# A change to a kernel

A Trainium2 kernel in Tile. Each change is traced through the code before it is run; then its result is given, and at the end why.

## The inputs

From the reference program:

~~~python
D_MODEL = 2048
BATCH = 1
SEQ = 256
DEPTH = 1
N_META = 16
POOL_WIDTH = D_MODEL // 2
POOL_WINDOWS = (2, 4, 8, 16)
N_POOL_GROUPS = len(POOL_WINDOWS)
POOL_GROUP_DIM = POOL_WIDTH // N_POOL_GROUPS
CONV_WIDTH = D_MODEL // 2
CONV_KERNEL = 31
D_FF = 4 * D_MODEL
IN_COLS = POOL_WIDTH + 2 * CONV_WIDTH + 2 * D_MODEL
RMS_EPS = 1e-6
LN_EPS = 1e-5
kernel_name = "hybrid_pool_conformer_gated_block"
_drawn_inputs = setup_inputs
def setup_inputs(seed: int = 0) -> dict:
    key = jax.random.key(seed)
    ks = jax.random.split(key, 24)
    f32 = jnp.float32
    n = lambda k, shape, s: jax.random.normal(k, shape, f32) * s
    gain = lambda k, shape: 1.0 + 0.05 * jax.random.normal(k, shape, f32)
    return {
        "x": jax.random.normal(ks[0], (BATCH, SEQ, D_MODEL), f32),
        "meta": n(ks[1], (N_META, D_MODEL), 1.0),
        "g_pre_mix": gain(ks[2], (DEPTH, D_MODEL)),
        "w_in": n(ks[3], (DEPTH, D_MODEL, IN_COLS), D_MODEL ** -0.5),
        "w_pool_grp": n(ks[4], (DEPTH, N_POOL_GROUPS, POOL_GROUP_DIM, POOL_GROUP_DIM), POOL_GROUP_DIM ** -0.5),
        "pool_scale": gain(ks[5], (DEPTH, POOL_WIDTH)),
        "w_pool_out": n(ks[6], (DEPTH, POOL_WIDTH, D_MODEL), POOL_WIDTH ** -0.5),
        "w_dw": n(ks[7], (DEPTH, CONV_KERNEL, CONV_WIDTH), CONV_KERNEL ** -0.5),
        "b_dw": n(ks[8], (DEPTH, CONV_WIDTH), 0.02),
        "conv_ln_g": gain(ks[9], (DEPTH, CONV_WIDTH)),
        "conv_ln_b": n(ks[10], (DEPTH, CONV_WIDTH), 0.02),
        "w_conv_out": n(ks[11], (DEPTH, CONV_WIDTH, D_MODEL), CONV_WIDTH ** -0.5),
        "w_o": n(ks[12], (DEPTH, D_MODEL, D_MODEL), D_MODEL ** -0.5),
        "g_post_mix": gain(ks[13], (DEPTH, D_MODEL)),
        "g_pre_mlp": gain(ks[14], (DEPTH, D_MODEL)),
        "w_up": n(ks[15], (DEPTH, D_MODEL, D_FF), D_MODEL ** -0.5),
        "w_down": n(ks[16], (DEPTH, D_FF, D_MODEL), D_FF ** -0.5),
        "g_post_mlp": gain(ks[17], (DEPTH, D_MODEL)),
    }
def setup_inputs(seed=0):
    import zlib
    import numpy as np
    out = dict(_drawn_inputs(seed))
    spreads = {}
    factors = {'b_dw': 3.682, 'conv_ln_b': 6.905}
    for name, (base, spread) in spreads.items():
        noise = np.random.default_rng([zlib.crc32(name.encode()), seed]).standard_normal(out[name].shape)
        drawn = base * np.exp(spread * noise) if base else spread * noise
        out[name] = __import__('jax').numpy.asarray(drawn.astype(out[name].dtype))
    for name, factor in factors.items():
        out[name] = (out[name] * factor).astype(out[name].dtype)
    return out
~~~

## The kernel

This version passes the check below. Parts that the changes do not touch are left out, as marked.

~~~python
from contextlib import ExitStack
import concourse.bass as bass
import concourse.tile as tile
from concourse import mybir
from concourse.masks import make_identity
from concourse._compat import with_exitstack
F32 = mybir.dt.float32
F32R = mybir.dt.float32r
I32 = mybir.dt.int32
AF = mybir.ActivationFunctionType
ALU = mybir.AluOpType
PSUM = bass.MemoryType.PSUM
P = 128
CK = 4
CW = 512
# ... lines 16 to 27 left out
        before = set()
# ... lines 29 to 44 left out
        after = [[] for _ in range(n)]
        for i, (_, _, _, before, _) in enumerate(self.work):
# ... lines 47 to 96 left out
def hybrid_block(ctx: ExitStack, tc: tile.TileContext, ins: dict, out: bass.AP):
# ... lines 98 to 101 left out
    M = meta.shape[0]
    L = M + T
    NT = T // P
    KD = D // P
    KM = 13
    w_in = ins["w_in"][0]
    w_grp = ins["w_pool_grp"][0]
    NG, GD, _ = w_grp.shape
    w_pool_out = ins["w_pool_out"][0]
    w_conv_out = ins["w_conv_out"][0]
    w_o = ins["w_o"][0]
    w_up = ins["w_up"][0]
    w_down = ins["w_down"][0]
    w_dw = ins["w_dw"][0]
    TAPS, CC = w_dw.shape
    PW = NG * GD
    KP = PW // P
    KC = CC // P
    FF = w_up.shape[1]
    PAD = TAPS - 1 - M
    assert PAD >= 0 and KP == KC == 8
    const = ctx.enter_context(tc.tile_pool(name="const", bufs=1))
    big = ctx.enter_context(tc.tile_pool(name="big", bufs=1))
    raws = ctx.enter_context(tc.tile_pool(name="raws", bufs=3))
    parts = ctx.enter_context(tc.tile_pool(name="parts", bufs=1))
    tmp = ctx.enter_context(tc.tile_pool(name="tmp", bufs=2))
    dram = ctx.enter_context(tc.tile_pool(name="dram", bufs=1, space=bass.MemoryType.DRAM))
    psA = ctx.enter_context(tc.tile_pool(name="psA", bufs=6, space=PSUM))
    psB = ctx.enter_context(tc.tile_pool(name="psB", bufs=2, space=PSUM))
    def f32(ap):
        return ap.bitcast(F32)
    def acc_tile(name):
        return psA.tile([P, CW], F32, tag="acc", name=name)
    def misc_tile(name):
        return psB.tile([P, CW], F32, tag="misc", name=name)
    ctx.enter_context(tc.manual_schedule())
    pending = []
    late = []
    LATER = (0, None)
    FETCH = (0, late)
    credit = {"us": 0.0}
    def flush(n=0):
        while len(late) > n:
            late.pop(0)()
    def drain(us=None):
        credit["us"] += us or 0.0
        while pending and (us is None or credit["us"] >= pending[0][0]):
            cost, f = pending[0]
            if f is late and late:
                if us is not None:
                    break
                flush()
            pending.pop(0)
            if callable(f):
                f()
                if us is not None:
                    credit["us"] -= cost
            elif f is None and us is not None:
                break
        credit["us"] = min(credit["us"], pending[0][0]) if pending else 0.0
    def columns(w, k0, nk, c0, shape=(CK, CW)):
        ck, cw = shape
        return [(w[(k0 + kc) * P:(k0 + kc + ck) * P, c0:c0 + cw]
                 .rearrange("(k p) c -> p k c", p=P), shape) for kc in range(0, nk, ck)]
    NB = D // CW
    G0 = PW + 2 * CC
    HALF = (2 * CK, CW // 2)
    HALF_CW = CW // 2
    w_vg = w_in[:, PW:PW + 2 * CC].rearrange("(k p) (h c) -> p k h c", p=P, h=2)[:, :, :, :HALF_CW]
    stream = [(w_vg[:, k:k + CK], (CK, CW)) for k in range(0, KD, CK)]
    FIRST = len(stream)
    for h in range(1, CC // HALF_CW):
        for c0 in (PW, PW + CC):
            stream += columns(w_in, 0, KD, c0 + h * HALF_CW, HALF)
    for h in range(PW // HALF_CW):
        stream += columns(w_in, 0, KD, h * HALF_CW, HALF)
    standing_chunks = set()
    for n in range(2 * D // CW):
        stream += columns(w_in, 0, KD, G0 + n * CW)
    stream.append((w_grp.rearrange("g (k p) c -> p (g k) c", p=P), (NG * GD // P, GD)))
# ... lines 182 to 188 stand in the diff
    standing_chunks.update(range(len(stream), len(stream) + NB + 2))
    stream += columns(w_up, 0, KD, 0)
    stream += columns(w_up, 0, KD, CW, HALF)
    opened = []
    at = {"n": 0, "parts": 0}
    LINE = 16
    KEYS = [f"{tag}{b}" for tag in ("lo", "hi") for b in range(3)]
    ready = {}
    def part_room(key, name):
        return parts.tile([P, CK * CW + 3 * LINE], F32R, tag=key, name=name)
    for key in KEYS:
        ready[key] = part_room(key, f"{key[:2]}_{key[2]}")
    def part_tile(tag, n, standing=False):
        key = f"{tag}{n % 3}"
        room = ready.pop(key) if key in ready else part_room(key, f"{tag}_{n}")
        place = 2 if standing and tag == "hi" else 1
        shift = (place - 1 - 3 * KEYS.index(key)) % 4 * LINE
        return room[:, shift:shift + CK * CW]
    def open_chunk(loads=None):
        n = at["n"]
        at["n"] += 1
        src, (rows, width) = stream[n]
        raw = raws.tile([P, CK * CW], F32, tag="raw", name=f"raw_{n}")
        hi, lo = (part_tile(tag, at["parts"], n in standing_chunks) for tag in ("hi", "lo"))
        at["parts"] += 1
        flat, (raw, hi, lo) = raw, (t.rearrange("p (k c) -> p k c", k=rows) for t in (raw, hi, lo))
        if n < FIRST:
            dst = raw.rearrange("p k (h c) -> p k h c", h=2)
            for load in loads or [(slice(i, i + 2), BOTH, nc.sync) for i in range(0, rows, 2)]:
                if callable(load):
                    load()
                    continue
                sl, halves_, queue = load
                for k in range(sl.start, sl.stop):
                    queue.dma_start(dst[:, k, halves_], src[:, k, halves_])
        else:
            nc.sync.dma_start(raw, src)
        pieces = rows if n < FIRST else 4 if n == FIRST else 1
        k = rows // pieces
        def high(sl, cs):
            nc.scalar.copy(hi[:, sl, cs], raw[:, sl, cs])
        def low(sl, cs):
            nc.vector.tensor_sub(lo[:, sl, cs], raw[:, sl, cs], f32(hi[:, sl, cs]))
        def piece(i, cs):
            def f():
                sl = slice(i * k, (i + 1) * k)
                high(sl, cs)
                low(sl, cs)
            return f
        todo = [piece(i, slice(0, width)) for i in range(pieces)]
        if n == 0:
            todo[:1] = [piece(0, slice(h * HALF_CW, (h + 1) * HALF_CW)) for h in range(2)]
        opened.append((hi, lo, todo, flat))
    def split_pieces(c):
        while opened[c][2]:
            opened[c][2].pop(0)()
    def fetch(ahead=2):
        for c in range(ahead + 1):
            if c == len(opened) and at["n"] < len(stream):
                open_chunk()
            if c < len(opened):
                split_pieces(c)
        flush()
        return opened.pop(0)[:2]
    rb = const.tile([P, L], F32, name="rb")
    nc.vector.memset(rb[:, :P], 1.0)
    ident = const.tile([P, P], F32, name="ident")
    make_identity(nc, ident)
    ones = const.tile([P, P], F32R, name="ones")
    nc.vector.tensor_copy(ones, rb[:, :P])
    warm = const.tile([P, 1], F32, name="warm")
    def warm_up(func):
        nc.scalar.activation(warm, f32(ones)[:, 0:1], func)
    const.tile([P, 8], F32, name="shift")
    x_in = big.tile([P, NT, D], F32, tag="k8", bufs=2, name="x_in")
    xv = x.rearrange("(t p) d -> p t d", p=P)
    XB = D // CW
    cols, n_cols = {}, 0
    for name in ("g_pre_mix", "pool_scale", "b_dw", "conv_ln_g", "conv_ln_b", "g_pre_mlp"):
        cols[name] = n_cols
# ... lines 269 to 278 left out
    def rows_to_columns(rows, n, name):
        pv = misc_tile(f"pv_{name}")
# ... lines 281 to 345 left out
    def x_tile(k):
        pt = misc_tile(f"xt_{k}")[:, :T]
# ... lines 348 to 386 left out
    def scale_rows():
        pb = misc_tile("pb")
# ... lines 389 to 527 left out
    def tap_columns():
        rows_to_columns(*other_rows)
        pt = misc_tile("taps_t")
# ... lines 531 to 587 left out
    def sum_items(key, dst, src):
# ... lines 589 to 598 left out
        def across():
            ln[key] = ps = misc_tile(f"cs_{key}")
# ... lines 601 to 639 left out
    after = []
# ... lines 641 to 668 left out
    for g in range(NG):
        for j in range(GK):
            q = g * GK + j
            acc = (acc_tile if q < KP - 2 else misc_tile)(f"acc_grp_{q}")[:, :T]
# ... lines 673 to 714 left out
    def source_o(key):
        return columns(w_o, key[0] * CK, CK, key[1] * CW)[0][0]
# ... lines 717 to 724 left out
    def feature_steps(n, t, mt):
        box = {}
        def turn():
            box["pt"] = pt = misc_tile(f"mt_{n}_{t}").rearrange("p (k c) -> p k c", k=CK)
            for i in range(CK):
                nc.tensor.transpose(pt[:, i, :], mt[:, i * P:(i + 1) * P], ident)
        dst = m[:, n * CK:(n + 1) * CK, :, t * P:(t + 1) * P]
        def high():
            nc.scalar.copy(dst[:, :, 0, :], box["pt"])
        def low():
            nc.vector.tensor_sub(dst[:, :, 1, :], box["pt"], f32(dst[:, :, 0, :]))
            if n < 2:
                nc.scalar.copy(A[:, t, n], box["pt"])
        return turn, high, low
    def mt_of(n, t):
        return mts[:, (n * NT + t) % (CC // CW * 2), :]
    def evac_conv(n):
        def f(t, acc):
            mt = mt_of(n, t)
            nc.vector.tensor_mul(mt, acc, sg[1][:, t, block(n)])
            nc.vector.tensor_add(mt, mt, sg[0][:, t, block(n)])
            blocks.extend(feature_steps(n, t, mt))
        return f
    def s_act_of(k):
        return ln["out"][:, k, :, :]
    A = big.tile([P, NT, 2, CK, P], F32, tag="a", name="A")
    def sums_of_m():
        a11, a12, a21, a22 = (A[:, t, h] for t in range(2) for h in range(2))
        nc.vector.tensor_sub(a11, a11, a21)
        nc.vector.tensor_sub(a21, a21, a22)
        nc.vector.scalar_tensor_tensor(a22, a11, -1.0, a22, op0=ALU.mult, op1=ALU.subtract)
        nc.vector.tensor_add(a12, a12, a22)
    mts = big.tile([P, CC // CW * 2, CW], F32, tag="c", name="mts")
    blocks = []
    for n in range(NB):
        after += blocks + [sums_of_m] * (n == 2)
        blocks.clear()
        project_t(s_act_of, KC, evac_conv(n), f"co{n}")
    og = big.tile([P, NT, D], F32, tag="k8", bufs=2, name="og")
    later = {}
    class Norm:
        def __init__(self, name):
            self.ssq = const.tile([P, NT, NB], F32, name=f"ssq_{name}")
            self.v, self.q, self.r = (const.tile([P, NT, 1], F32, name=f"{n}_{name}")
                                      for n in "vqr")
        def start(self, t, eps=RMS_EPS):
            nc.vector.reduce_sum(self.v[:, t], self.ssq[:, t, :NB - 1], axis=mybir.AxisListType.X)
            nc.vector.tensor_scalar(self.v[:, t], self.v[:, t], 1.0 / D, eps,
                                    op0=ALU.mult, op1=ALU.add)
        def steps(self, t, last=None):
            v, q, r = self.v[:, t], self.q[:, t], self.r[:, t]
            def root():
                nc.vector.scalar_tensor_tensor(v, self.ssq[:, t, NB - 1:] if last is None else last,
                                               1.0 / D, v, op0=ALU.mult, op1=ALU.add)
                nc.scalar.activation(q, v, AF.Sqrt)
            def newton1():
                nc.vector.reciprocal(r, q)
                nc.vector.scalar_tensor_tensor(q, r, v, r, op0=ALU.mult, op1=ALU.mult)
            def newton2():
                nc.vector.tensor_scalar(q, q, -0.5, 1.5, op0=ALU.mult, op1=ALU.add)
                nc.vector.tensor_mul(r, r, q)
            return root, newton1, newton2
        def finish(self, t):
            for f in self.steps(t):
                f()
    norm1 = Norm("mix")
    norm3 = Norm("mlp")
    def square_of(src, norm, t, n, scale=1.0):
        junk = tmp.tile([P, CW], F32, tag="junk", bufs=1, name=f"sq_{norm}_{n}_{t}")
        nc.scalar.activation(junk, src, AF.Square, scale=scale, accum_out=norm[:, t, n:n + 1])
    def last_factor(dst, acc, n):
        nc.vector.tensor_mul(dst, acc, later["g_mix"][:, block(n)])
    def residual(t, n):
        nc.vector.scalar_tensor_tensor(
            h1[:, t, block(n)], og[:, t, block(n)], norm1.r[:, t], h1[:, t, block(n)],
            op0=ALU.mult, op1=ALU.add)
    def m_of(k):
        return m[:, k, :, :]
    plan = Plan()
    HALVES = ("hi", "lo")
    SA1, SA2, SA3, SA4 = ((1, 0), (1, 1), (0, 0), (0, 1))
    B_OF = {"1": (0, 0), "2": (1, 0), "3": (1, 1), "5": (0, 0), "6": (0, 0), "4": (0, 0),
            "7": (1, 1)}
# ... lines 808 to 817 stand in the diff
    room_of[2] = raws.tile([P, CK * CW], F32, tag="raw", name="raw_o2")
    wide_room = big.tile([P, 2, CK * CW], F32, tag="s1", name="raw_o")
    for b in range(2):
# ... lines 821 to 827 stand in the diff
    def block_key(g, n):
        kb, j = B_OF[n]
        return kb, COLS_OF[g] + j
    def raw_key(s):
        if s[0] == "P" and s[1] in "5647":
            return s[1] == "7", "sum"
        return block_key(*s) if s[0] in COLS_OF else (int(s[2]), int(s[1]))
    for e in range(2):
        room_of[5 + e] = early_sums[:, e]
    def room_view(room):
        return room_of[room][:, :CK * CW].rearrange("p (k c) -> p k c", k=CK)
    last_use, wanted = {}, []
    for i, s in enumerate(steps):
        key = raw_key(s)
        last_use[key] = i
        if s[1:] == "6" and s[0] == "P":
            last_use[block_key("P", "3")] = i
        if s[1:] == "4" and s[0] in COLS_OF:
            last_use[block_key(s[0], "2")] = i
        if s == "P6":
            key = block_key("P", "3")
        if key not in wanted and key not in room_at:
            wanted.append(key)
    wanted += [("U", n) for n in range(3)]
    def loads_o():
        while wanted and free_rooms:
            key = wanted[0]
            if key[0] == "U":
                free_rooms.sort()
                if free_rooms[0] > 2:
                    return
                src, (rows, _) = stream[UP0 + key[1]]
            else:
                src, rows = source_o(key), CK
            wanted.pop(0)
            room = room_at[key] = free_rooms.pop(0)
            ahead = room == 2 and "raw2" not in plan.writer
            plan.add("SP", 0.0 if ahead else 3.2, lambda room=room, src=src, rows=rows:
                     nc.sync.dma_start(room_of[room][:, :CK * CW].rearrange(
                         "p (k c) -> p k c", k=rows), src),
                     writes=(f"raw{room}",), late=0.0 if ahead else 2.0)
    def add_second(g, room):
        src = source_o((0, COLS_OF[g] + 1))
        plan.add("POOL", 5.9, lambda: nc.gpsimd.dma_start(room_view(room), src, accum_op=ALU.add),
                 reads=(f"raw{room}",), writes=(f"raw{room}",), late=4.0)
    banks_o = {}
    boxes = {}
    first_p = at["parts"] - 2
    for i in range(2):
        boxes[i] = dict(zip(HALVES, opened[i][:2]))
    opened.clear()
    def split_room(i, room, rows=CK, up=False):
        box, n, q = boxes.setdefault(i, {}), first_p + i, (first_p + i) % 3
        raw = room_of[room][:, :CK * CW]
        def high():
            box["flat"] = part_tile("hi", n, up)
            nc.scalar.copy(box["flat"], raw)
            box["hi"] = box["flat"].rearrange("p (k c) -> p k c", k=rows)
        def low():
            lo = part_tile("lo", n, up)
            nc.vector.tensor_sub(lo, raw, f32(box["flat"]))
            box["lo"] = lo.rearrange("p (k c) -> p k c", k=rows)
        plan.add("ACT", 1.83, high, reads=(f"raw{room}",), writes=(f"hi{q}",))
        plan.add("DVE", 2.22, low, reads=(f"raw{room}", f"hi{q}"), writes=(f"lo{q}",))
    def place_h1():
        later["h1"] = big.tile([P, NT, D], F32, tag="k8", bufs=2, name="h1")
        nc.sync.dma_start(later["h1"], xv)
    def add_rooms(to, room):
        a_, b_ = room_of[to][:, :CK * CW], room_of[room][:, :CK * CW]
        plan.add("DVE", 2.22, lambda: nc.vector.tensor_add(a_, a_, b_),
                 reads=(f"raw{to}", f"raw{room}"), writes=(f"raw{to}",))
    def weights_o(i):
        s = steps[i]
        room = room_at[raw_key(s)]
        g, n = s[0], s[1:]
        if n == "6":
            add_rooms(room, room_at[block_key(g, "3")])
        if n == "4":
            add_rooms(room, room_at[block_key(g, "2")])
        if i >= 2:
            split_room(i, room)
        if s == "R1":
            add_second(g, room)
        if g == "R" and n in ("3", "6") and {g + "3", g + "6"} <= set(steps[:i + 1]):
            add_second(g, room_at[block_key(g, "3")])
        for key, last in last_use.items():
            if last == i and room_at[key] < 5:
                free_rooms.append(room_at[key])
        if i == load_h1:
            plan.add("SP", 6.4, place_h1, writes=("raw5", "raw6"), late=2.0)
        loads_o()
    def forms_o(f):
        dst, src, name = Sf[:, f[0], f[1]], A[:, f[0], f[1]], f"S{f[0]}{f[1]}"
        plan.add("ACT", 0.53, lambda: nc.scalar.copy(dst[:, :, 0, :], src), reads=("A",),
                 writes=(name,))
        plan.add("DVE", 0.62, lambda: nc.vector.tensor_sub(dst[:, :, 1, :], src,
                                                           f32(dst[:, :, 0, :])),
                 reads=("A", name), writes=(name,))
    def multiply(acc, box, form, start, stop, ks=range(CK)):
        for k in ks:
            for n, (a_, w_) in enumerate(((0, "hi"), (0, "lo"), (1, "hi"))):
                nc.tensor.matmul(acc, form(k, a_), box[w_][:, k, :],
                                 start=start and k == 0 and n == 0, stop=stop and k == CK - 1 and n == 2, skip_group_check=True)
# ... lines 931 to 936 stand in the diff
        q = (first_p + i) % 3
        parts_ = [f"hi{q}", f"lo{q}"]
        def add(bank, form, names, start, stop):
            begun.add(bank)
            plan.add("PE", 2.72, lambda: multiply(banks_o[bank], boxes[i], form, start, stop),
                     reads=parts_ + names, writes=(bank,))
        if s[0] == "X":
            n, kb = int(s[1]), int(s[2])
            for t in range(1 if i >= len(steps) - 2 else NT):
                bank = f"c{t}{n}"
# ... lines 947 to 953 stand in the diff
            at_ = FORM_OF[n]
# ... lines 955 to 961 stand in the diff
                     writes=(f"st{j}",))
        for t, c, sign in GIVES_O.get(n, ()):
            def f(name=f"c{t}{COLS_OF[g] + c}", add_=(nc.vector.tensor_add if sign > 0 else
                                                      nc.vector.tensor_sub)):
                add_(banks_o[name], banks_o[name], st)
            gives.append((j, f"c{t}{COLS_OF[g] + c}", lambda f=f, j=j, name=f"c{t}{COLS_OF[g] + c}":
                          plan.add("DVE", 0.62, f, reads=(f"st{j}",), writes=(name,))))
    def new_banks(make, *names):
        for name in names:
            def f(name=name):
                banks_o[name] = make(f"o_{name}")
            plan.add("PE", 0.0, f, writes=(name,) + (("mt0", "mt1") if make is misc_tile else ()))
    def m_last(t):
        f_pe, f_hi, f_lo = feature_steps(NB - 1, t, mt_of(NB - 1, t))
        plan.add("PE", 0.45, f_pe, writes=(f"mt{t}",))
        plan.add("ACT", 0.53, f_hi, reads=(f"mt{t}",), writes=(f"m3{t}",))
        plan.add("DVE", 0.62, f_lo, reads=(f"mt{t}", f"m3{t}"), writes=(f"m3{t}",))
    def load_g_mix():
        later["g_mix"] = g = big.tile([P, D], F32, tag="a", name="g_mix")
        nc.gpsimd.dma_start(g, ins["g_post_mix"].broadcast_to([P, D]))
    def evac_o(n, t, bank):
        plan.add("ACT", 0.65, lambda: square_of(banks_o[bank], norm1.ssq, t, n), reads=(bank,),
                 writes=("junk", f"ssq{t}"))
        plan.add("DVE", 0.62, lambda: last_factor(og[:, t, block(n)], banks_o[bank], n),
                 reads=(bank, "g_mix"), writes=(f"og{t}{n}",))
    new_banks(acc_tile, *(f"c{t}{n}" for n in range(NB - 1) for t in range(NT)))
    loads_o()
    for f in (SA4, SA1, SA2, SA3):
        forms_o(f)
    plan.add("POOL", 3.2, load_g_mix, writes=("A", "g_mix"), late=3.0)
    for i in range(2):
        weights_o(i)
    last_step, made = {}, []
    for i, s in enumerate(steps):
        for n in ((COLS_OF[s[0]], COLS_OF[s[0]] + 1) if s[0] in COLS_OF else (int(s[1]),)):
            last_step[n] = i
    for i, s in enumerate(steps):
# ... lines 999 to 1004 stand in the diff
                plan.add("PE", 0.0, lambda t=t: banks_o.update({f"c{t}3": acc_tile(f"o_c{t}3")}),
                         writes=(f"c{t}3", f"c{t}0"))
        product_o(i)
        for entry in list(gives):
            if entry[1] in begun:
                gives.remove(entry)
                entry[2]()
# ... lines 1012 to 1018 stand in the diff
                    evac_o(n, t, f"c{t}{n}")
        if i == max(last_step[n] for n in range(NB - 1)):
            for t in range(NT):
                plan.add("DVE", 0.4, lambda t=t: norm1.start(t), reads=(f"ssq{t}",),
                         writes=(f"v{t}",))
    assert not gives
    split_room(len(steps), room_at["U", 0], CK, True)
    at["parts"] = first_p + len(steps) + 1
    at["n"] += 3
    early = {}
    def split_early(n, tag, gone):
        raw = room_of[room_at["U", n]][:, :CK * CW]
        def high():
            early[n] = both = big.tile([P, 2, CK * CW], F32R, tag=tag, name=f"parts_up{n}")
            nc.scalar.copy(both[:, 0, :], raw)
        def low():
            nc.vector.tensor_sub(early[n][:, 1, :], raw, f32(early[n][:, 0, :]))
        name = f"raw{room_at['U', n]}"
        plan.add("ACT", 1.83, high, reads=(name,), writes=[f"early{n}"] + gone)
        if n == 2:
            return low
        plan.add("DVE", 2.22, low, reads=(name, f"early{n}"), writes=(f"early{n}",))
    split_early(1, "s0", [f"S{t}{h}" for t in range(2) for h in range(2)])
    late_low = split_early(2, "s1", ["raw3", "raw4"])
    plan.emit()
    h1 = later["h1"]
    last_o = [banks_o["c03"], banks_o["c13"]]
    two = [boxes[len(steps) - 2], boxes[len(steps) - 1]]
    ups = [(boxes[len(steps)]["hi"], boxes[len(steps)]["lo"])]
    ups += [tuple(early[n][:, e, :].rearrange("p (k c) -> p k c", k=CK) for e in range(2))
            for n in (1, 2)]
    u2 = m
    def u2_tiles(t0, n, k0, nk):
        pt = misc_tile(f"ht_{t0}_{k0}").rearrange("p (k c) -> p k c", k=nk)
        for i in range(nk):
            for t in range(n):
                nc.tensor.transpose(pt[:, i, t * P:(t + 1) * P],
                                    h1[:, t0 + t, (k0 + i) * P:(k0 + i + 1) * P], ident)
        sl = slice(t0 * P, (t0 + n) * P)
        def high():
            for i in range(nk):
                nc.scalar.activation(u2[:, k0 + i, 0, sl], pt[:, i, :], AF.Copy,
                                     scale=col("g_pre_mlp", k0 + i))
        def low(i):
            nc.vector.scalar_tensor_tensor(
                u2[:, k0 + i, 1, sl], pt[:, i, :], col("g_pre_mlp", k0 + i),
                f32(u2[:, k0 + i, 0, sl]), op0=ALU.mult, op1=ALU.subtract)
        return high, low
    assert NT == 2 and NB == 4 and CK == 4
    def last_block(t):
        last_factor(og[:, t, block(NB - 1)], last_o[t], NB - 1)
    square_of(last_o[0], norm1.ssq, 0, NB - 1)
    norm1.finish(0)
    for n in range(2):
        residual(0, n)
    last_block(0)
    def both(parts):
        high, low = parts
        high()
        for i in range(CK):
            low(i)
    multiply(last_o[1], two[0], m_block(1, 2), False, False)
    multiply(last_o[1], two[1], m_block(1, 3), False, False, (0, 1))
    both(u2_tiles(0, 1, 0, CK))
    multiply(last_o[1], two[1], m_block(1, 3), False, True, (2, 3))
    square_of(last_o[1], norm1.ssq, 1, NB - 1)
    high, low = u2_tiles(0, 1, CK, CK)
    chain = norm1.steps(1)
    chain[0]()
    high()
    residual(0, 2)
    for i, f in enumerate(chain[1:]):
        f()
        low(i)
    for i in range(len(chain) - 1, CK):
        low(i)
    residual(1, 0)
    accs = acc_tiles("up00")
    def up_high(kc, t):
        for k in range(CK):
# ... lines 1099 to 1143 left out
    F = F_raw[:, :NT * D // 2].rearrange("p (t n c) -> p t n c", t=NT, n=2)
# ... lines 1145 to 1155 left out
    banks["a"] = misc_tile("bank_a")
    banks["b"] = misc_tile("bank_b")
# ... lines 1158 to 1161 left out
    PLAIN = "X3 U0a0+ X1 U0a1+ X4 P1 X2 U0b0+ add:P P5 U0b1+ P3 P6 U1a0+ P7 U1a1+ P2 P4 U1b0+"
    BLOCKS = "P1 U0a0+ U0a1+ P5 U0b0+ P6 add:P U0b1+ P7 P3 P4 Q3 Q1 P2 U1a0+ Q5 U1a1+ Q2 add:Q Q6 Q4 Q7 U1b0+"
# ... lines 1164 to 1173 left out
    RAW_OF = {"P1": "B11", "P5": "B11", "P6": "B11", "P4": "B11", "P3": "B22", "P7": "B12",
              "P2": "B21", "Q1": "X1", "Q5": "X1", "Q6": "X1", "Q4": "X1", "Q3": "X4",
              "Q7": "X3", "Q2": "X2"}
    SUM_FOR = {"P6": ("B11", "B22"), "P4": ("B11", "B21"), "Q6": ("X1", "X4"), "Q4": ("X1", "X2")}
    BRINGS = {"P1": ("B11", "B12"), "Q1": ("X1", "X3"), "add:P": ("B12", "B22"),
# ... lines 1179 to 1182 left out
    def source(what, i):
        if what[0] == "U":
            h, pr, c = int(what[1]), "ab".index(what[2]), int(what[3])
            return columns(w_up, c * HALF[0], HALF[0], i * PF + h * CW + pr * HALF_CW, HALF)[0]
        h, n = AT[what]
        return columns(w_down, (i * 2 + h) * KH, KH, n * CW)[0]
# ... lines 1189 to 1192 left out
    for s, i in steps:
        if s == "R":
            continue
        if m_ >= len(opened):
            if s in SUM_FOR:
                uses.append((m_, "sum", [(r, i) for r in SUM_FOR[s]]))
# ... lines 1199 to 1212 left out
    room_at = {}
    def load(r):
        src, (rows, width) = source(*r)
        room = room_at[r] = free_rooms.pop(0)
# ... lines 1217 to 1224 left out
    slots = [(first_n + m_) % 3 for m_ in range(len(opened))]
# ... lines 1226 to 1228 left out
    wide_from = 1 + products.index("P5")
    oldest = [first_n % 3, (first_n + 1) % 3, (first_n + 2) % 3]
    oldest = oldest[len(opened):] + oldest[:len(opened)]
    before = {}
# ... lines 1233 to 1235 left out
        slot = next(q for q in oldest if q != FOURTH or products[m_][0] != "U")
        oldest.remove(slot)
        oldest.append(slot)
        before[m_] = max((e for e, q in enumerate(slots) if q == slot), default=-1)
        slots.append(slot)
    def part_of(tag, m_, standing):
# ... lines 1242 to 1245 left out
        return later["pair"][:, HALVES.index(tag), :]
# ... lines 1247 to 1260 left out
    def weights(m_):
        while uses and uses[0][0] <= m_:
            done = len(last_use_order) - len(uses)
            at_, what, raws_ = uses.pop(0)
            rooms = [room_at[r] for r in raws_]
            names = [f"raw{r}" for r in rooms]
            if what == "sum":
# ... lines 1268 to 1277 left out
            for r in raws_:
                if last_use[r] == done:
                    free_rooms.append(room_at[r])
# ... lines 1281 to 1435 left out
    FORM = {"P1": (0, A1), "P2": (1, A1), "P3": (1, S4), "P4": (1, A2), "P5": (0, S1),
            "P6": (1, S2), "P7": (0, S3)}
    FORM.update({"Q" + s[1]: f for s, f in FORM.items()})
    BANK = {"P1": "a", "P6": "a", "P7": "a", "P4": "a", "P5": "b", "P3": "b", "P2": "b"}
    BANK.update({"Q1": "a", "Q6": "a", "Q7": "a", "Q5": "b", "Q2": "x00", "Q3": "x10",
                 "Q4": "x01"})
    OPENS = ("P1", "P5", "P2", "Q1", "Q5")
    GIVES = {"P1": (0, 0, 1), "P2": (0, 0, 1), "P3": (0, 1, 1), "P4": (1, 0, 1),
             "P5": (1, 1, 1), "P6": (0, 1, -1), "P7": (1, 1, -1)}
    GIVES_X = {"Q1": [("x00", 1)], "Q6": [("x10", -1)], "Q7": [("x01", 1), ("x11", -1)],
               "Q5": [("x10", 1), ("x11", 1)]}
    given = set()
    def give(s, i):
        t, n, sign = GIVES[s]
        first_ = (t, n) not in given
        given.add((t, n))
        bank, dst, name = banks[BANK[s]], F[:, t, n, :], f"F{2 * t + n}"
        def f():
            if first_:
                nc.vector.tensor_scalar_mul(dst, bank, float(sign))
            else:
                (nc.vector.tensor_add if sign > 0 else nc.vector.tensor_sub)(dst, dst, bank)
        plan.add("DVE", 0.62, f, reads=(BANK[s], name), writes=(name,))
    def give_x(s):
        box = {}
        bank = BANK[s]
        def save():
            box["st"] = tmp.tile([P, CW], F32, tag="junk", bufs=1, name=f"st_{s}")
            nc.scalar.copy(box["st"], banks[bank])
        plan.add("ACT", 0.5, save, reads=(bank,), writes=("junk",))
# ... lines 1466 to 1472 left out
    def product_up(m_, s, i):
        h, pr, c = int(s[1]), "ab".index(s[2]), int(s[3])
# ... lines 1475 to 1597 left out
    for e, cs in enumerate(col_halves):
        plan.add("DVE", 0.35, lambda e=e, cs=cs: nc.vector.tensor_copy(
            banks["ab"[e]][:, cs], banks["x11"][:, cs]), reads=("x11",), writes=("ab"[e],))
# ... lines 1601 to 1627 left out
    for e, cs in enumerate(col_halves):
        for w, s in ends:
            h = AT[s][0]
            plan.add("PE", 1.36, lambda w=w, h=h, e=e, cs=cs: down(
                banks["ab"[e]][:, cs], split_at[w], h, A2, False, h == 1, cs),
                reads=half_names(w) + act_names(h, A2), writes=("ab"[e],))
        def half_done(e=e, cs=cs):
            s_ = banks["ab"[e]][:, cs]
# ... lines 1636 to 1651 left out
        plan.add("DVE", 1.2, half_done, reads=("ab"[e], "v1"),
# ... lines 1653 to 1656 left out
_INS = ["x", "meta", "g_pre_mix", "w_in", "w_pool_grp", "pool_scale", "w_pool_out", "w_dw",
        "b_dw", "conv_ln_g", "conv_ln_b", "w_conv_out", "w_o", "g_post_mix", "g_pre_mlp",
# ... lines 1659 to 1675 left out
~~~

## The check

Each version is built for the chip and then run in the instruction-level simulator with its race detector on. The run must end, and the outputs must be finite and agree with the reference within bounds. A version can fail by a data race, a semaphore race, a deadlock, NaN or inf, wrong values, a read of memory that it has not written, or a refusal by the build. The simulator fills memory that was never written with NaN and refuses most reads of bytes that still belong to an earlier tile. Tile gives a tile its slot at its first write; tiles of one tag take their slots in the order in which the code first writes them, while other ready work may be reordered; a deadlock over slots is found when the kernel is built. The race detector takes semaphore waits and drains, with what follows from them, as order. Queue order serves between TensorE's matmuls and transposes, except in the row-tile case below; on another engine it does not order a compute instruction's write after an earlier compute instruction's read, whatever the distance. It also counts as data races, when nothing orders them, two engines on one PSUM bank and 32-partition quadrant, reads included; two matmuls from different row tiles of one tiling mode into one bank and quadrant; and two Pool instructions in which different Q7 cores both read or both write the same 16 partitions, the cores being counted from each operand's start partition. A wait on an engine's compute instruction covers its earlier compute instructions. Most reads of SBUF or PSUM bytes last written under another tensor's name are refused, padding included.

## Change 1, to the kernel above

~~~diff
--- before.py
+++ after.py
@@ -182,7 +182,7 @@
     for w, nk in ((w_pool_out, KP), (w_conv_out, KC)):
         for n in range(NB):
             stream += columns(w, 0, nk, n * CW)
-    stream += columns(w_o, CK, CK, 0) + columns(w_o, 0, CK, 0)
+    stream += columns(w_o, CK, CK, 0) + columns(w_o, 2 * CK, CK, 0)
     UP0 = len(stream)
     PF = 2 * CW
     NP = FF // PF
@@ -808,10 +808,10 @@
     A_OF = {"1": (0, 0), "2": (0, 1), "4": (1, 1)}
     FORM_OF = {"3": SA4, "5": SA1, "6": SA2, "7": SA3}
     COLS_OF = {"P": 0, "R": 2}
-    INTO = {"1": "a", "6": "a", "7": "a", "4": (1, 0), "2": (0, 0), "3": (0, 1), "5": (1, 1)}
+    INTO = {"4": (1, 0), "2": (0, 0), "3": (0, 1), "5": (1, 1)}
     GIVES_O = {"1": [(0, 0, 1)], "6": [(0, 1, -1)], "7": [(1, 0, 1), (1, 1, -1)],
                "5": [(0, 1, 1)]}
-    STEPS = "P2 P1 X22 P5 P6 P3 X02 X03 P7 P4 H R1 X13 R3 R5 R2 R6 X12 R7 X23 R4 X32 X33"
+    STEPS = "P2 X02 P1 P5 P3 P6 X03 R1 P7 X22 P4 X12 R3 R5 X13 R6 H R2 R7 X23 R4 X32 X33"
     flush()
     assert at["n"] == UP0 and len(opened) == 2
     room_of = {b: opened[b][3] for b in range(2)}
@@ -821,7 +821,7 @@
         room_of[3 + b] = wide_room[:, b, :]
     Sf = big.tile([P, NT, 2, CK, 2, P], F32R, tag="s0", name="forms_o")
     free_rooms = [2, 3, 4]
-    room_at = {(1, 0): 0, (0, 0): 1, (False, "sum"): 5, (True, "sum"): 6}
+    room_at = {(1, 0): 0, (2, 0): 1, (False, "sum"): 5, (True, "sum"): 6}
     steps = STEPS.split()
     load_h1 = steps.index("H")
     steps.remove("H")
@@ -931,6 +931,7 @@
     def m_block(t, kb):
         return lambda k, a_: m[:, kb * CK + k, a_, t * P:(t + 1) * P]
     begun = set()
+    given = [0]
     gives = []
     def product_o(i):
         s = steps[i]
@@ -947,7 +948,7 @@
                 add(bank, m_block(t, kb), [f"m{kb}{t}"], bank not in begun, kb == 3)
             return
         g, n = s
-        bank = INTO[n] if n in "167" else "c%d%d" % (INTO[n][0], COLS_OF[g] + INTO[n][1])
+        bank = "ab"["PR".index(g)] if n in "167" else "c%d%d" % (INTO[n][0], COLS_OF[g] + INTO[n][1])
         if n in A_OF:
             form, names = m_block(*A_OF[n]), []
         else:
@@ -955,7 +956,8 @@
             form, names = (lambda k, a_: Sf[:, at_[0], at_[1], k, a_, :]), [f"S{at_[0]}{at_[1]}"]
         add(bank, form, names, n == "1" or bank not in begun, True)
         if n in GIVES_O:
-            j = int(n == "5")
+            j = given[0] % 2
+            given[0] += 1
             st = og[:, j, block(NB - 1)]
             assert all(j != j_ for j_, _, _ in gives)
             plan.add("ACT", 0.5, lambda: nc.scalar.copy(st, banks_o[bank]), reads=(bank,),
@@ -999,6 +1001,8 @@
         for w in range(max(i, 2), min(i + 3, len(steps))):
             if w not in boxes:
                 weights_o(w)
+        if s == "P1":
+            new_banks(misc_tile, "a", "b")
         if s in ("R3", "R5", "X32", "X33") and "c03" not in made:
             made.append("c03")
             for t in range(NT):
@@ -1012,7 +1016,6 @@
         if i == 0:
             for t in range(NT):
                 m_last(t)
-            new_banks(misc_tile, "a")
         for n in range(NB - 1):
             if last_step[n] == i:
                 for t in range(NT):
~~~

### Trace

1. The hunks, in order.
 - Stream: the second preloaded `w_o` chunk becomes `columns(w_o, 2 * CK, CK, 0)` (rows 1024 to 1535) instead of rows 0 to 511. The shape is the same.
 - Tables: `INTO` loses "1", "6" and "7"; `STEPS` is reordered and H moves.
 - `room_at`: `(0, 0): 1` becomes `(2, 0): 1`.
 - `given = [0]` is a new counter.
 - `bank`: "a" for P and "b" for R (tag `misc`, PSUM).
 - `j`: alternates over the two staging places `og[:, j, block(3)]`.
 - `new_banks(misc_tile, "a", "b")` moves from after step 0 to just before P1.

2. Do the preloaded parts meet the right steps? `boxes[0]` and `boxes[1]` come from `opened`. Step 0 is P2: `B_OF["2"]` = (1, 0), so key (1, 0), rows 512 to 1023, which is the first chunk. Step 1 is X02: key `(int(s[2]), int(s[1]))` = (2, 0), column 0, K block 2, which is the second chunk. Its product uses `m_block(t, 2)`, matching. Column start 0 and shape (CK, CW) are as before, so UP0 is unchanged.

3. Steps after H is removed: 0 P2, 1 X02, 2 P1, 3 P5, 4 P3, 5 P6, 6 X03, 7 R1, 8 P7, 9 X22, 10 P4, 11 X12, 12 R3, 13 R5, 14 X13, 15 R6, 16 R2, 17 R7, 18 X23, 19 R4, 20 X32, 21 X33. There are 22, as before, and `load_h1` = 16. The set is the same: seven P, seven R, eight X. The last two are still X32 and X33, which the tail code finishes for t=1 through `two`.

4. Rooms, by hand. `wanted`: (0,0), (1,1), (3,0), (0,2), (2,2), (2,1), (1,3), (3,1), (1,2), (3,2), (2,3), (3,3), U0 to U2.
 - At the start: (0,0) to room 2, (1,1) to 3, (3,0) to 4.
 - `weights_o(1)` frees room 1: (0,2) to 1.
 - w=2 (P1) splits room 2 and frees it: (2,2) to 2.
 - w=5 (P6) adds room 3 into room 5, splits, frees 3: (2,1) to 3.
 - w=6 frees 4: (1,3) to 4.
 - w=7 (R1) splits 1, then `add_second` into 1.
 - w=9 frees 2: (3,1) to 2.
 - w=10 (P4) adds room 0 into 5, frees 0: (1,2) to 0.
 - w=11 frees 3: (3,2) to 3.
 - w=14 frees 2: (2,3) to 2.
 - w=17 frees 4: (3,3) to 4.
 - w=18 frees 3; the U branch sees 3 > 2 and returns.
 - w=19 (R4) frees 1 and 0: U0 to 0, U1 to 1.
 - w=20 frees 2: U2 to 2.
 Every key is in a room when its weights step looks it up, and all three U chunks land below 3. Room 4 is last read by X33, and `split_early(2, "s1", ["raw3", "raw4"])` names both wide rooms.

5. Do the in-place sums survive the new order? Room 5 serves P5 (3), gains (1,1) for P6 (5), then (1,0) for P4 (10): the old sequence of sums. P3 now precedes P6; it only splits room 3, and `last_use[(1,1)]` is raised to 5. For R: R1 splits (0,2) before the accumulate; R5 (13) reads the sum; R6 (15) adds (1,3). The condition `{R3, R6} <= set(steps[:i + 1])` first holds at 15, so room 4 gains (0,3) after R3's split and R6's add, before R7 (17). R4 (19) adds (1,2), kept until then. The sums hold. How `early_sums` is filled is left out; the printed lines give it no tie to the exchanged chunk.

6. Does P5 or R5 stage a bank that already holds something else? P5 goes to c11; before it only c00, c10 and a are written. R5 goes to c13, made at R3; R3 writes c03, and R7's give into c13 comes at 17. Both stages hold only the product wanted.

7. Staging slots. `given` yields P1 j=0, P5 j=1, P6 j=0, R1 j=1, P7 j=0, R5 j=1, R6 j=0, R7 j=1. Pending gives:
 - P1 to c00: begun, issued at once.
 - P5 to c01 waits until P3 begins it, and is issued at step 4.
 - P6 to c01: at once.
 - R1 to c02 waits, since c02 first begins at X22 (9); meanwhile P7 takes j=0, so the assertion sees 1 against 0.
 - P7 to c10 (begun by X02) and c11 (begun by P5): at once.
 - R5 and R6 to c03, R7 to c12 and c13: at once.
 R5 reuses j=1 after R1's give at 9. The `gives` list ends empty. Could the later `given = set()` spoil the counter? It is in the same function, but `product_o` reads the counter only when called, all before that line.

8. Bank a carries P1 (start), P1+P6, P1+P6+P7, each save reading it by name before the next product writes it. R1 now comes before P7 and would have cleared a shared bank; it uses b, where R1, R6 and R7 run in that order. Gives are Vector writes, which by the Trainium skill's PSUM page leave the `has_written` bits alone; every receiving bank was begun by a matmul first, so the bits there are set and later products add.

9. Misc slots: bufs=2. Step 0's `m_last` uses both for mt_3_0 and mt_3_1. `new_banks` writes names mt0 and mt1 in the plan, so it follows the ACT and DVE readers added at step 0. P1 then takes one slot, R1 the other. No misc tile is needed again inside the plan. Is there a slot cycle afterwards? `u2_tiles` needs slots after plan emission; a is last read by P7's save, b by R7's save, both earlier. No wait runs backwards.

10. acc slots: six banks, then c03 and c13 at R3 (12). They need c00 and c10 free. `last_step[0]` = 10 (P4), and `evac_o(0, t)` is added there, after P7's give into c10. The name pair `(c{t}3, c{t}0)` orders them.

11. X03 (6) reads m3, named from `m_last` at step 0. X02 reads m2, which has no writer in the plan; the old X22 at step 2 read the same block, and the project loop puts column 2's feature steps into `after` before the n=3 call. How `after` is drained is left out. Tile tracks the bytes themselves.

12. H: `place_h1` writes raw5 and raw6 names at step 16, after P7's split (8) and P4's (10). og is first written at P1's save, before h1's first write, so the order on tag k8 is kept. `norm1.start` falls at step 19, after evacuations of columns 0 (10), 1 (14) and 2 (19).

13. Nothing found breaks. The riskiest new access is R1's stage, held in j=1 across P7; the alternating counter and its assertion close it. Next is R1 between P6 and P7, closed by the separate bank b. Remaining doubt lies in left-out plan and `early_sums` lines. The forecast is that the version passes.

Verdict before the run: it passes the check (chance of passing: 85 in 100).

### Result

The version passed the check.

## Why change 1 passed

A near version deadlocked:

~~~text
DeadlockException: Deadlock detected!
Tile mt_3_1_3752 (needed by I-3753, InstMatmult from kernel.py::730) is waiting for a slot of tag 'misc' of pool 'psB' (bufs=2); all of that tag's slots are held by mt_3_0_3745, o_a_3724.
If the tiles on a line above must be live at the same time, raise bufs= for their tag or give some of them another tag.
  line 1675, in kernel: with tile.TileContext(nc) as tc:
~~~

From that version to this one:

~~~diff
--- before.py
+++ after.py
@@ -812,5 +812,5 @@
     GIVES_O = {"1": [(0, 0, 1)], "6": [(0, 1, -1)], "7": [(1, 0, 1), (1, 1, -1)],
                "5": [(0, 1, 1)]}
-    STEPS = "P1 P2 X22 P5 P6 P3 X02 X03 P7 P4 H R1 X13 R3 R5 R2 R6 X12 R7 X23 R4 X32 X33"
+    STEPS = "P2 X02 P1 P5 P3 P6 X03 R1 P7 X22 P4 X12 R3 R5 X13 R6 H R2 R7 X23 R4 X32 X33"
     flush()
     assert at["n"] == UP0 and len(opened) == 2
~~~

The riskiest place is the two-slot `misc` tag of `psB`. Step 0 adds `m_last(0)` and `m_last(1)`, each needing a misc tile (`mt_3_0`, `mt_3_1`). Bank `a` needs one from P1 until P7's save, and bank `b` one from R1 until R7's.

The moved `if s == "P1": new_banks(misc_tile, "a", "b")` stands before `product_o(i)`, while `m_last` runs after the product at `i == 0`. With `P2 X02 P1` in `STEPS`, `m_last` comes two steps before the banks. The planned writes of `("mt0", "mt1")` then put both banks behind the ACT and DVE readers of the mt tiles, and both slots come free.

The near version differs only in its `STEPS` string, which begins with P1. There the banks precede `m_last`, and P1 writes `a` first. The message shows this: `mt_3_1` waits while `mt_3_0` and `o_a` hold both slots. `o_a` stays live until P7, so only one slot is left for two mt tiles. Likely the readers of `mt_3_0` stood on ACT or DVE behind work that waits for a product after the transposes of `mt_3_1`; the message does not name them.

The deciding rule is that a tile takes its slot at its first write, as the check states, and keeps it until its last access; the message shows two tiles still holding theirs.

The trace in hindsight. Step 9 decided it: it names both slots, the mt names and the banks' later start. It relies on P1 following step 0 without saying that a P1-first order breaks it, which is the near version's fault. Recounted and right: the room sequence of step 4, the staging slots of step 7, and the column evacuations at 10, 14 and 19. Step 5 leaves the filling of `early_sums` open and step 11 the draining of `after`; both rest on left-out lines. The pass settles, for the simulator, the doubts about rooms, staging and `early_sums`; the chip is not run.

To carry over. When a reordered step list moves the point where long-lived banks take slots of a small PSUM tag, check that short-lived tiles of that tag are allocated and read out first, or that enough slots remain for them.
